# A change to a kernel

A Trainium2 kernel in Tile for eight cores. Each change is traced through the code before it is run; then its result is given, and at the end why.

## The inputs

From the reference program:

~~~python
D_MODEL = 2048
BATCH = 1
SEQ = 256
DEPTH = 1
N_META = 16
LEAD = 128
N_PAD = LEAD - N_META
MIX_WIDTH = D_MODEL
ATTN_HEADS = 8
ATTN_QK_DIM = 64
ATTN_V_DIM = 2 * ATTN_QK_DIM
ATTN_WIDTH = ATTN_HEADS * ATTN_V_DIM
DN_HEADS = 8
DN_DK = 128
DN_DV = 128
DN_WIDTH = DN_HEADS * DN_DV
CONV_K = 4
CHUNK = 64
Q_BLOCK = 128
FFN_HIDDEN = -(-8 * D_MODEL // (3 * 256)) * 256
EPS = 1e-6
NEG = -1e30
A_Q = ATTN_HEADS * 2 * ATTN_QK_DIM
A_K = ATTN_HEADS * 2 * ATTN_QK_DIM
A_V = ATTN_WIDTH
D_Q = DN_HEADS * DN_DK
D_K = DN_HEADS * DN_DK
D_V = DN_WIDTH
D_Z = DN_WIDTH
D_B = DN_HEADS
D_A = DN_HEADS
COL_SIZES = (A_Q, A_K, A_V, D_Q, D_K, D_V, D_Z, D_B, D_A)
SPLITS = tuple(int(s) for s in np.cumsum(COL_SIZES)[:-1])
IN_COLS = int(sum(COL_SIZES))
CONV_CH = D_Q + D_K + D_V
kernel_name = "hymba_diffattn_gdn_alibi_meta"
_drawn_inputs = setup_float32
def setup_float32(seed: int = 0) -> dict:
    key = jax.random.key(0)
    ks = jax.random.split(key, 20)
    f32 = jnp.float32
    def normal(k, shape, scale):
        return jax.random.normal(k, shape, f32) * scale
    def gain(k, shape):
        return 1.0 + 0.02 * jax.random.normal(k, shape, f32)
    dt = jnp.exp(jax.random.uniform(ks[13], (DEPTH, DN_HEADS), f32,
                                    math.log(1e-3), math.log(1e-1)))
    return {
        "x": normal(ks[0], (BATCH, SEQ, D_MODEL), 1.0),
        "meta_tokens": normal(ks[1], (N_META, D_MODEL), 1.0),
        "attn_norm_w": gain(ks[2], (DEPTH, D_MODEL)),
        "w_in": normal(ks[3], (DEPTH, D_MODEL, IN_COLS), D_MODEL ** -0.5),
        "q_norm_w": gain(ks[4], (DEPTH, ATTN_QK_DIM)),
        "k_norm_w": gain(ks[5], (DEPTH, ATTN_QK_DIM)),
        "lambda_q1": normal(ks[6], (DEPTH, ATTN_QK_DIM), 0.1),
        "lambda_k1": normal(ks[7], (DEPTH, ATTN_QK_DIM), 0.1),
        "lambda_q2": normal(ks[8], (DEPTH, ATTN_QK_DIM), 0.1),
        "lambda_k2": normal(ks[9], (DEPTH, ATTN_QK_DIM), 0.1),
        "subln_w": gain(ks[10], (DEPTH, ATTN_V_DIM)),
        "conv_w": normal(ks[11], (DEPTH, CONV_CH, CONV_K), CONV_K ** -0.5),
        "a_log": jnp.log(jax.random.uniform(ks[12], (DEPTH, DN_HEADS), f32, 1.0, 16.0)),
        "dt_bias": dt + jnp.log(-jnp.expm1(-dt)),
        "o_norm_w": gain(ks[14], (DEPTH, DN_DV)),
        "w_out": normal(ks[15], (DEPTH, MIX_WIDTH, D_MODEL), MIX_WIDTH ** -0.5),
        "ffn_norm_w": gain(ks[16], (DEPTH, D_MODEL)),
        "w_gate": normal(ks[17], (DEPTH, D_MODEL, FFN_HIDDEN), D_MODEL ** -0.5),
        "w_up": normal(ks[18], (DEPTH, D_MODEL, FFN_HIDDEN), D_MODEL ** -0.5),
        "w_down": normal(ks[19], (DEPTH, FFN_HIDDEN, D_MODEL), FFN_HIDDEN ** -0.5),
    }
def setup_float32(seed=0):
    import zlib
    import numpy as np
    out = dict(_drawn_inputs(seed))
    spreads = {}
    factors = {'q_norm_w': 6.302,
     'k_norm_w': 5.383,
     'lambda_q1': 4.22,
     'lambda_k2': 8.0,
     'subln_w': 4.808,
     'o_norm_w': 7.491,
     'ffn_norm_w': 4.589}
    for name, (base, spread) in spreads.items():
        noise = np.random.default_rng([zlib.crc32(name.encode()), seed]).standard_normal(out[name].shape)
        drawn = base * np.exp(spread * noise) if base else spread * noise
        out[name] = __import__('jax').numpy.asarray(drawn.astype(out[name].dtype))
    for name, factor in factors.items():
        out[name] = (out[name] * factor).astype(out[name].dtype)
    return out
def setup_inputs():
    return {k: jnp.asarray(v).astype(jnp.bfloat16) for k, v in setup_float32(0).items()}
~~~

## The kernel

This version passes the check below. Parts that the changes do not touch are left out, as marked.

~~~python
from contextlib import ExitStack
import numpy as np
import concourse.bass as bass
from concourse import mybir
F = mybir.ActivationFunctionType
OP = mybir.AluOpType
AX = mybir.AxisListType
BF = mybir.dt.bfloat16
F32 = mybir.dt.float32
F32R = mybir.dt.float32r
ALL = ("core_a", "core_b", "hbm")
NM = 16
NT = 272
KT = 16
HC = 704
NLV = 7
def input_shard_spec():
    col = (None, None, ALL)
    return {"w_out": col, "w_gate": col, "w_up": col, "w_down": col}
def _tables():
    import ml_dtypes
    i = np.arange(128)
    ident = np.eye(128)
    tg = (i[:, None] > i[None, :]).astype(np.float32)
    lev = []
    for s in range(1, NLV + 1):
# ... lines 27 to 29 left out
        lev.append((same & lo & hi).astype(np.float64))
    cb = np.concatenate([ident, tg] + lev, axis=1).astype(ml_dtypes.bfloat16)
    tok = np.arange(NT)
    bias = np.zeros((8, 128, 144 + 272))
# ... lines 34 to 46 left out
def kernel(tc, ins, outs):
    nc = tc.nc
    V, S, G, T, SP = nc.vector, nc.scalar, nc.gpsimd, nc.tensor, nc.sync
# ... lines 50 to 55 left out
    with ExitStack() as top:
# ... lines 57 to 59 left out
        NB = {"pj": 3, "s": 5}
        es = ExitStack()
        eb = es.enter_context(tc.sbuf_pool(name="eb", bufs=1))
        def st(shape, dt, name):
            return sb.tile(shape, dt, name=name)
        def ps(tag, dt=F32):
            return pp.tile([128, 512 if dt == F32 else 1024], dt, name="ps_" + tag + "L" + str(__import__("sys")._getframe(1).f_lineno), tag=tag, bufs=NB[tag])
        def drive(ready, chains):
            free, made = {}, dict(ready)
            hop = {"P": 0.2, "V": 0.14, "A": 0.14, "G": 0.14, "": 0.0}
            banks = [0.0] * NB["s"]
            def pull(g, late, t, last):
                try:
                    y = next(g)
                except StopIteration:
                    return None
                y = (y, "", "") if isinstance(y, str) else y + ("",) * (3 - len(y))
                o = y[0].rstrip("+-")
                io = y[0][len(o) :]
                return [g, late, t, last, o[0], float(o[1:]), io.count("+"), io.count("-"), y[1].split(), y[2].split()]
            live = [s for s in (pull(g, d, 0.0, "") for g, d in chains) if s]
            while live:
                best = None
                for j, (_, late, t, last, e, _, take, _, need, _) in enumerate(live):
                    if take > len(banks) or any(n not in made for n in need):
                        continue
                    t = max([t] + [made[n] for n in need]) + (hop[last] if last != e else 0.06)
                    t = max(t, free.get(e, 0.0))
                    if take:
                        t = max(t, sorted(banks)[take - 1] + 0.1)
                    if best is None or t + late < best[0] - 1e-9:
                        best = (t + late, j, t)
                assert best is not None, [s[8] for s in live]
                _, j, t = best
                g, late, _, _, e, d, take, give, _, sets = live[j]
                t += d
                banks = sorted(banks)[take:] + [t] * give
                free[e] = t
                for n in sets:
                    made[n] = t + (0.14 if e == "P" else 0.08)
                n = pull(g, late, t, e)
                if n is None:
                    live.pop(j)
                else:
                    live[j] = n
            return made
        S.preload_act_table_set("natural_log_exp_and_others")
        xT = eb.tile([128, KT, NT], BF, name="xT")
        S.dma_start_transpose(out=xT[:, :, 16:144], in_=ins["x"][0, 0:128, :])
        S.dma_start_transpose(out=xT[:, :, 144:272], in_=ins["x"][0, 128:256, :])
        pid = SP.partition_id()
        vt1 = st([16, 128], BF, "vt1")
        G.dma_start(out=vt1[:], in_=ins["attn_norm_w"][0].rearrange("(k p) -> k p", p=128))
        cb = st([128, 2 * 128], BF, "cb")
        G.dma_start(out=cb[:], in_=cb_d[:, 0:256])
        ident, tg = cb[:, 0:128], cb[:, 128:256]
        meta = eb.tile([16, 2048], BF, name="meta")
        G.dma_start(out=meta[:], in_=ins["meta_tokens"][:, :])
        w3 = ins["w_in"][0].rearrange("(k p) f -> p k f", p=128)
        def load_w(col, name, nq=2):
            t = eb.tile([128, KT, 128], BF, name=name)
            n = KT // nq
            for q in range(nq):
                SP.dma_start(
                    out=t[:, n * q : n * q + n, :], in_=w3[:, n * q : n * q + n, bass.ds(pid * 128 + col, 128)]
                )
            return t
        cw = st([128, 3, 4], BF, "cw")
        SP.dma_start(
            out=cw[:], in_=ins["conv_w"][0].rearrange("(c p) j -> p c j", c=3)[bass.ds(pid * 128, 128), :, :]
        )
        sel = st([16, 2], F32, "sel")
        SP.dma_start(out=sel[:], in_=sel_d[bass.ds(pid * 16, 16), :])
        vt2 = st([8, 128], BF, "vt2")
        SP.dma_start(
            out=vt2[0:2, :], in_=ins["ffn_norm_w"][0, bass.ds(pid * 256, 256)].rearrange("(k p) -> k p", p=128)
        )
        dtr = st([1, 2], BF, "dtr")
        V.memset(dtr[:], 0.0)
        SP.dma_start(out=dtr[:, 1:2], in_=ins["dt_bias"][0:1, bass.ds(pid, 1)])
        alog = st([128, 1], BF, "alog")
        SP.dma_start(out=alog[:], in_=ins["a_log"][0:1, bass.ds(pid, 1)].to_broadcast([128, 1]))
        for r, nm in ((2, "q_norm_w"), (3, "k_norm_w")):
            SP.dma_start(
                out=vt2[r : r + 1, :].rearrange("p (a f) -> p a f", a=2),
                in_=ins[nm][0:1, None, :].to_broadcast([1, 2, 64]),
# ... lines 146 to 151 left out
        wba = eb.tile([128, KT, 128], BF, name="wba")
        V.memset(wba[:, :, 16:128], 0.0)
        SP.dma_start(out=wba[:, :, 0:16], in_=w3[:, :, 7168:7184])
        PJ = ["dk", "dq", "dv", "k", "q", "z", "v"]
        COL = {"q": 0, "k": 1024, "v": 2048, "dq": 3072, "dk": 4096, "dv": 5120, "z": 6144}
        W = {}
        lev = eb.tile([128, NLV, 128], BF, name="lev")
        bias = st([128, 416], BF, "bias")
        par = st([128, 2], F32, "par")
        for i, nm in enumerate(PJ):
            W[nm] = load_w(COL[nm], "w_" + nm)
            if i == 2:
                SP.dma_start(out=lev[:], in_=cb_d[:, 256:].rearrange("p (s f) -> p s f", s=NLV))
            if i == 4:
                SP.dma_start(out=bias[:], in_=bias_d[bass.ds(pid * 128, 128), :])
        SP.dma_start(out=par[:], in_=par_d[bass.ds(pid, 1), :].to_broadcast([128, 2]))
        ones = st([128, 128], BF, "ones")
        V.memset(ones[:], 1.0)
# ... lines 170 to 186 left out
        for nm in ("dk", "dv", "dq"):
            xin[nm] = st([128, 3 + NT], BF, "xin_" + nm)
            V.memset(xin[nm][:, 0:3], 0.0)
        def warm(n):
            p = ps("s")
            for _ in range(n):
                T.matmul(p[:, 0:128], ones[:], ones[:], start=True, stop=True)
        warm(46)
        p = ps("s", BF)
        T.transpose(p[:, 0:16], vt1[:], ident[0:16, 0:16])
        vc1 = st([128, 16], F32, "vc1")
        V.tensor_copy(vc1[:], p[:, 0:16])
        p = ps("s", BF)
        for k in range(KT):
            T.transpose(p[:, 16 * k : 16 * k + 16], meta[:, 128 * k : 128 * k + 128], ident[0:16, 0:16])
        V.tensor_copy(xT[:, :, 0:16], p[:, 0:256].rearrange("p (k t) -> p k t", k=KT))
        xres = st([128, 2, 256], BF, "xres")
        SP.dma_start(out=xres[:], in_=xT[:, bass.ds(pid * 2, 2), 16:272])
        wo = st([128, KT, 256], BF, "wo")
        SP.dma_start(out=wo[:], in_=ins["w_out"][0].rearrange("(k p) f -> p k f", p=128))
        wg, wu = [], []
        g3 = ins["w_gate"][0].rearrange("(k p) f -> p k f", p=128)
        u3 = ins["w_up"][0].rearrange("(k p) f -> p k f", p=128)
        CH = ((0, 384), (384, 320))
        def load_gu(tg_, tu_, ch, qs_):
            c0, n = CH[ch]
            if len(wg) == ch:
                wg.append(tg_)
                wu.append(tu_)
            for q in qs_:
                SP.dma_start(out=wg[ch][:, 8 * q : 8 * q + 8, :], in_=g3[:, 8 * q : 8 * q + 8, c0 : c0 + n])
                SP.dma_start(out=wu[ch][:, 8 * q : 8 * q + 8, :], in_=u3[:, 8 * q : 8 * q + 8, c0 : c0 + n])
        GU0 = [st([128, KT, CH[0][1]], BF, f"w{c}0") for c in "gu"]
        load_gu(*GU0, 0, (0, 1))
        xw = eb.tile([128, KT, NT], BF, name="xw")
        TB = ((0, 16), (16, 128), (144, 128))
        dg = eb.tile([128, 3, 4, 128], BF, name="dg")
# ... lines 224 to 228 left out
        ident_f = st([128, 128], F32, "ident_f")
        G.tensor_copy(ident_f[:], ident)
        G.memset(leo[:, 128:256], 1.0)
        G.memset(leo0[:, 16:NT], 1.0)
        G.tensor_scalar(le, tg, -1.0, 1.0, op0=OP.mult, op1=OP.add)
        G.tensor_copy(leo0[:, 0:16], leo[0:16, 0:16])
        for c in (1, 2, 0):
            for j in range(4):
                G.tensor_scalar(dg[:, c, j, :], ident, cwf[:, c, j : j + 1], 1.0, op0=OP.mult, op1=OP.mult)
        def rsq(dst, src, scale, bias_ap, lbias=None):
            S.activation(dst, src, F.Ln, bias=bias_ap, scale=scale)
            if lbias is None:
                S.activation(dst, dst, F.Exp, scale=-0.5)
            else:
                S.activation(dst, dst, F.Exp, scale=-0.5, bias=lbias)
        rstd = st([128, NT], F32, "rstd")
        def norm_x():
            for g in range(8):
                yield "V0.4", "x", f"xw{g}"
                for j in range(2 * g, 2 * g + 2):
                    V.tensor_scalar(xw[:, j, :], xT[:, j, :], vc1[:, j : j + 1], None, op0=OP.mult)
        sumsq_t = {}
        epr = st([1, NT], F32R, "epr")
        def sumsq():
            sqs = sumsq_t
            for g in range(3):
                yield "A1.0", "x" + " add0" * (g == 2), f"sq{g}"
                sqs[g] = eb.tile([128, 4, NT], BF, name=f"sq{g % 2}")
                S.activation(sqs[g][:], xT[:, 4 * g : 4 * g + 4, :], F.Square)
        def sumsq3():
            yield "V0.6", "x xw7", "sq3"
            sumsq_t[3] = eb.tile([128, 4, NT], BF, name="sq3")
            V.tensor_tensor(sumsq_t[3][:], xT[:, 12:16, :], xT[:, 12:16, :], op=OP.mult)
        def sums():
            for g in range(2):
                yield "V0.6", ("sq0 sq1 xw3", "sq2 sq3")[g], f"add{g}"
                s0, s1 = sumsq_t[2 * g], sumsq_t[2 * g + 1]
                V.tensor_tensor(s1[:], s0[:], s1[:], op=OP.add)
                for j in range(4):
                    yield "P0.14" if g + j else "P0.14+"
                    if g + j == 0:
                        pss = ps("s")
# ... lines 271 to 282 left out
        PW = {nm: (W[nm], 16 if nm in "qz" else 0) for nm in PJ}
        pjt = {}
        def proj_ba():
            for k in range(KT):
                yield "P0.14" if k else "P0.14+", f"w_ba xw{k // 2}"
                if k == 0:
                    p = ps("s")
# ... lines 290 to 295 left out
            for c, (t0, n) in enumerate(TB):
                T.matmul(p[0:n, 2 * c : 2 * c + 2], baT[:, t0 : t0 + n], sel[:], start=True, stop=False)
                T.matmul(p[0:n, 2 * c : 2 * c + 2], ones[0:1, 0:n], dtr[:], start=False, stop=True)
            yield "V0.2-", "", "p_ba"
            V.tensor_copy(vb[0:16, 0, :], p[0:16, 0:2])
            V.tensor_copy(vb[:, 1:3, :], p[:, 2:6].rearrange("p (c f) -> p c f", c=2))
        def projections():
            for i, nm in enumerate(PJ):
                wait = f"p_{PJ[i - 3]}" if i >= 3 else ""
                w, lo = PW[nm]
                for k in range(KT):
                    yield "P0.14", f"w_{nm}{k // 8} xw{k // 2} {wait}", "pp_" + nm if k == KT - 1 else ""
                    if k == 0:
                        pjt[nm] = ps("pj")
                    T.matmul(pjt[nm][:, 0 : NT - lo], w[:, k, :], xw[:, k, lo:], start=(k == 0), stop=(k == KT - 1))
        def evict(nm, dst):
            yield "V0.36", f"rstd pp_{nm}", "p_" + nm
            V.tensor_tensor(dst, pjt[nm][:, 0 : NT - PW[nm][1]], rstd[:, PW[nm][1] :], op=OP.mult)
        def silu(e, m):
            yield "A0.32"
            S.activation(e, m, F.Exp, scale=-1.0)
            yield "A0.32"
            S.activation(e, e, F.Ln, bias=1.0)
            yield "A0.32"
            S.activation(e, e, F.Exp, scale=-1.0)
        def dn_conv(o, c, lo, name):
# ... lines 322 to 324 left out
            for j in range(4):
                yield "P0.14" if j else "P0.14+"
                if j == 0:
                    y = ps("s")
# ... lines 329 to 332 left out
            e = eb.tile([128, n], F32, name="e_" + name)
            yield from silu(e[:], m[:])
            if name == "dv":
                yield "G0.85"
                G.tensor_tensor(o[:], m[:], e[:], op=OP.mult)
            else:
                yield "V0.35"
                V.tensor_tensor(o[:], m[:], e[:], op=OP.mult)
        def l2n(o, s_, n, lbias, sets, name):
            q = st([128, n], BF, "sq_" + name)
            if name == "dq":
                yield "A0.28"
                S.activation(q[:], s_[:], F.Square)
            else:
                yield "V0.2"
                V.tensor_tensor(q[:], s_[:], s_[:], op=OP.mult)
# ... lines 349 to 352 left out
            r = eb.tile([128, n], F32, name="r_l2")
            S.activation(r[:], z[:, 0:n], F.Ln, bias=eps[:])
            yield "A0.32"
            if lbias is None:
                S.activation(r[:], r[:], F.Exp, scale=-0.5)
            else:
                S.activation(r[:], r[:], F.Exp, scale=-0.5, bias=lbias)
            yield "V0.35", "", sets
# ... lines 361 to 370 left out
        def dn_k():
            yield from dn_conv(ks, 1, 0, "dk")
            yield from l2n(kn, ks, NT, None, "kn", "dk")
        def decays():
# ... lines 375 to 385 left out
            yield "V0.45"
            V.scalar_tensor_tensor(gt[:], vb[:, :, 1], 0.0, nab[:], op0=OP.max, op1=OP.add)
            ghl = st([128, 3, 2], BF, "ghl")
            V.tensor_scalar(ghl[:, :, 0], gt[:], ea[:], None, op0=OP.mult)
            V.scalar_tensor_tensor(ghl[:, :, 1], gt[:], ea[:], ghl[:, :, 0], op0=OP.mult, op1=OP.subtract)
            yield "P1.4++"
            gr, gc = ps("s"), ps("s")
            T.matmul(gc[0:16, 0:2], le[0:16, 0:16], ghl[0:16, 0, :], start=True, stop=True)
            T.matmul(gc[:, 2:4], ones[0:16, :], ghl[0:16, 0, :], start=True, stop=False)
            T.matmul(gc[:, 2:4], le, ghl[:, 1, :], start=False, stop=True)
            T.matmul(gc[:, 4:6], ones[0:16, :], ghl[0:16, 0, :], start=True, stop=False)
            T.matmul(gc[:, 4:6], ones[:], ghl[:, 1, :], start=False, stop=False)
            T.matmul(gc[:, 4:6], le, ghl[:, 2, :], start=False, stop=True)
            for e in range(2):
                T.matmul(
                    gr[:, 0:NT], ghl[0:16, 0, e : e + 1].to_broadcast([16, 128]), leo0[:], start=(e == 0), stop=False
                )
                T.matmul(
                    gr[:, 16:NT], ghl[:, 1, e : e + 1].to_broadcast([128, 128]), leo[:], start=False, stop=False
                )
                T.matmul(
                    gr[:, 144:NT], ghl[:, 2, e : e + 1].to_broadcast([128, 128]), le, start=False, stop=(e == 1)
                )
            yield "A0.3"
# ... lines 410 to 413 left out
            ncol = st([128, 3], F32, "ncol")
            V.tensor_reduce(ncol[0:16, 0:1], gc[0:16, 0:2], axis=AX.X, op=OP.add, negate=True)
            V.tensor_reduce(
                ncol[:, 1:3], gc[:, 2:6].rearrange("p (b e) -> p b e", b=2), axis=AX.X, op=OP.add, negate=True
            )
            yield "V0.07", "", "beta"
            V.tensor_scalar(nbeta[:], beta[:], -1.0, None, op0=OP.mult)
            for d, n, c, lo, w in ((dec1, 128, 1, 16, "A0.35"), (dec2, 128, 2, 144, "A0.2"), (dec0, 16, 0, 0, "A0.35-")):
                yield w
                S.activation(d[:], gr[0:n, lo:NT], F.Relu, bias=ncol[0:n, c : c + 1])
                yield "A0.31" if c != 2 else "A0.2", "", f"dec{c}"
                S.activation(d[:], d[:], F.Exp, scale=-1.0)
            yield "G0.35"
# ... lines 427 to 433 left out
        us = [eb.tile([128, NLV, 128], BF, name=f"u{c}") for c in (1, 2)]
# ... lines 435 to 461 left out
        def inverse(u, n, levels, c):
            f = n / 128
            yield "V0.14", f"u{c}"
            x = wk.tile([n, 2, n], BF, name=f"inv{c}")
            V.tensor_tensor(x[:, 1, :], u[:, 0, :], ident[0:n, 0:n], op=OP.add)
            yield "P0.07+"
            q = ps("s", BF)
            T.transpose(q[0:n, 0:n], x[:, 1, :], ident[0:n, 0:n])
            yield "V0.13-"
            V.tensor_copy(x[:, 0, :], q[0:n, 0:n])
            for s in range(2, levels + 1):
                yield "P0.08+", f"v{c}" if s > 2 and c else ""
                q = ps("s")
                T.matmul(q[0:n, 0:n], u[:, s - 1, :], x[:, 0, :], start=True, stop=True)
                yield f"A{0.06 + 0.1 * f}-"
                y = wk.tile([n, n], BF, name=f"invy{c}")
                S.copy(y[:], q[0:n, 0:n])
                last = s == levels
                yield "P0.15+"
# ... lines 481 to 483 left out
                T.matmul(q[0:n, n : 2 * n], y[:], x[:, 1, :], start=True, stop=True)
                yield f"V{0.08 + 0.26 * f}-", "", f"t{c}" if last else ""
                x_ = x
                x = wk.tile([n, 2, n], BF, name=f"inv{c}")
                lo = n if last else 0
                V.tensor_tensor(
                    x[:].rearrange("p a b -> p (a b)")[:, lo:],
                    q[0:n, lo : 2 * n],
                    x_[:].rearrange("p a b -> p (a b)")[:, lo:],
                    op=OP.add,
                )
            xts[c] = x[:, 1, :]
# ... lines 496 to 524 left out
        def dn_v():
            yield from dn_conv(vs, 2, 0, "dv")
            yield "P0.4+"
            p = ps("s", BF)
            for c, (t0, n) in enumerate(TB):
                T.transpose(p[0:n, 128 * c : 128 * c + 128], vs[:, t0 : t0 + n], ident)
            yield "V0.33-", "", "v12"
            V.tensor_copy(v0[:], p[0:16, 0:128])
            V.tensor_copy(v12[:].rearrange("p a b -> p (a b)"), p[:, 128:384])
        wq8 = st([128, 1], F32, "wq8")
        nlam = st([128, 1], F32, "nlam")
        sub8 = st([128, 1], F32, "sub8")
        vc = st([128, 8], F32, "vc")
        ka = st([128, NT], F32R, "ka")
        qa = st([128, 256], F32R, "qa")
        osend = [st([128, 256], BF, f"osend{a}") for a in range(2)]
        def att_consts():
            yield "P0.05+", "vt2"
            p = ps("s", BF)
            T.transpose(p[:, 0:8], vt2[:], ident[0:8, 0:8])
            yield "V0.75-"
            V.tensor_copy(vc[:], p[:, 0:8])
            V.tensor_scalar(wq8[:], vc[:, 2:3], 0.125, None, op0=OP.mult)
            lam = st([128, 1], F32, "lam")
            V.tensor_tensor(lam[:], vc[:, 6:7], vc[:, 7:8], op=OP.mult)
            lam2 = st([128, 2], F32, "lam2")
            V.tensor_scalar(lam2[:], mlo[:], lam[:], None, op0=OP.mult)
            V.tensor_scalar(sub8[:], vc[:, 4:5], 0.8, None, op0=OP.mult)
            yield "P0.05+"
            p = ps("s")
            T.matmul(p[:, 0:2], ones_f[:], lam2[:], start=True, stop=True)
            yield "A0.06-"
            S.activation(lam2[:], p[:, 0:2], F.Exp)
            yield "V0.27", "", "vc"
            V.tensor_tensor(nlam[:], lam2[:, 1:2], lam2[:, 0:1], op=OP.subtract)
            V.tensor_scalar(nlam[:], nlam[:], -0.2, None, op0=OP.add)
        def qk_norm(n, name):
            raw = lambda: pjt[name][:, 0:n]
            yield "A0.37", "pp_" + name
            q = st([128, n], BF, "sqn_" + name)
            S.activation(q[:], raw(), F.Square)
            yield "P0.3+", "epr"
            z = ps("s")
            T.matmul(z[:, 0:n], blk[:], q[:], start=True, stop=False)
            T.matmul(z[:, 0:n], ones_f[0:1, :].bitcast(F32R), epr[:, NT - n :], start=False, stop=True)
            yield "A0.37-"
            rr = eb.tile([128, n], F32, name="rr_" + name)
            S.activation(rr[:], z[:, 0:n], F.Ln, scale=1.0 / 64)
            yield "A0.32"
            S.activation(rr[:], rr[:], F.Exp, scale=-0.5)
            yield "V0.41", "vc", "p_" + name
            dst, w = (ka, vc[:, 3:4]) if name == "k" else (qa, wq8[:])
            V.scalar_tensor_tensor(dst[:], raw(), w, rr[:], op0=OP.mult, op1=OP.mult)
        pts = {}
        prs = {}
        asum = [st([128, 2], F32, f"asum{h}") for h in range(2)]
        def scores(h, m):
            nk = 144 + 128 * h
            yield f"P{nk * 0.001}+", "bias p_q p_k"
            s_ = ps("s")
            T.matmul(s_[:, 0:nk], ident, bias[:, 144 * h : 144 * h + nk], start=True, stop=False)
            T.matmul(
                s_[:, 0:nk],
                qa[64 * m : 64 * m + 64, 128 * h : 128 * h + 128],
                ka[64 * m : 64 * m + 64, 0:nk],
                start=False,
                stop=True,
            )
            yield f"V{0.07 + nk / 1000}"
            mx = st([128, 1], F32, f"mx{h}{m}")
            V.tensor_reduce(mx[:], s_[:, 0:nk], axis=AX.X, op=OP.max, negate=True)
            yield f"A{0.2 + nk / 1000}-", "", f"e{h}{m}"
            e = st([128, nk], F32, f"pexp{h}{m}")
            S.activation(e[:], s_[:, 0:nk], F.Exp, bias=mx[:], accum_out=asum[h][:, m : m + 1])
            prs[h, m] = e
        def softmax(h):
            nk = 144 + 128 * h
            sm = asum[h]
            yield "V0.35", f"e{h}0 e{h}1 vc"
            pr = [prs[h, 0], prs[h, 1]]
            V.reciprocal(sm[:], sm[:])
# ... lines 606 to 609 left out
            pm = st([128, nk], BF, f"pm{h}")
            V.scalar_tensor_tensor(pm[:], pr[0][:], sm[:, 0:1], pr[1][:], op0=OP.mult, op1=OP.add)
            yield f"P{0.3 + 0.1 * h}+"
            q = ps("s", BF)
            T.transpose(q[0:16, 0:128], pm[:, 0:16], ident)
            for c in range(h + 1):
                T.transpose(q[:, 128 + 128 * c : 256 + 128 * c], pm[:, 16 + 128 * c : 144 + 128 * c], ident)
            yield "A0.16"
            pt0 = st([16, 128], BF, f"pt0{h}")
            S.copy(pt0[:], q[0:16, 0:128])
            yield f"V{0.13 + 0.07 * h}-"
            pt = st([128, 128 + 128 * h], BF, f"pt{h}")
            V.tensor_copy(pt[:], q[:, 128 : 256 + 128 * h])
            yield f"P{0.14 + 0.07 * h}+", "va"
            po = ps("s")
            T.matmul(po[:, 0:128], va[0:16, 0, :], pt0[:], start=True, stop=False)
            for c in range(h + 1):
                T.matmul(po[:, 0:128], va[:, 1 + c, :], pt[:, 128 * c : 128 * c + 128], start=False, stop=(c == h))
            yield "A0.16"
            q = st([128, 128], BF, f"sq_oa{h}")
            S.activation(q[:], po[:, 0:128], F.Square)
            yield "P0.07"
            T.matmul(po[:, 256:384], ones[:], q[:], start=True, stop=True)
            yield "A0.25"
            rr = st([128, 128], F32, f"rr_oa{h}")
            S.activation(rr[:], po[:, 256:384], F.Ln, bias=eps[:], scale=1.0 / 128)
            yield "A0.2"
            S.activation(rr[:], rr[:], F.Exp, scale=-0.5)
            yield "V0.26-"
            V.scalar_tensor_tensor(osend[0][:, 128 * h : 128 * h + 128], po[:, 0:128], sub8[:], rr[:], op0=OP.mult, op1=OP.mult)
            yield "V0.0", "", f"oa{h}"
        def att_v():
            yield from evict("v", vT[:])
            yield "P0.4+"
            p = ps("s", BF)
            for c, (t0, n) in enumerate(TB):
                T.transpose(p[0:n, 128 * c : 128 * c + 128], vT[:, t0 : t0 + n], ident)
            yield "A0.4-", "", "va"
            S.copy(va[0:16, 0, :], p[0:16, 0:128])
            S.copy(va[:, 1:3, :].rearrange("p a b -> p (a b)"), p[:, 128:384])
        gz = st([128, 256], F32, "gz")
        def z_gate():
            yield from evict("z", zr[:])
            yield "V0.2", "vc"
            V.tensor_scalar(zr[:], zr[:], -40.0, None, op0=OP.max)
            e = eb.tile([128, 256], F32, name="e_dk")
            yield from silu(e[:], zr[:])
            yield "V0.4", "", "gz"
            V.scalar_tensor_tensor(gz[:], zr[:], vc[:, 5:6], e[:], op0=OP.mult, op1=OP.mult)
        ys = {}
        tt = [st([128, 128], F32, f"t_od{h}") for h in range(2)]
        def dn_out():
            yield "P0.05+", "t0 v12"
            q = ps("s")
            T.matmul(q[0:16, 0:128], xts[0], v0[:], start=True, stop=True)
            yield "A0.17-"
            y0 = st([16, 128], BF, "y0")
            S.copy(y0[:], q[0:16, 0:128])
            ys[0] = y0
            for h in range(2):
                yield "P0.2+"
                q = ps("s")
                T.matmul(q[:, 0:128], w0[:, 16 + 128 * h : 144 + 128 * h], ys[0][:], start=True, stop=(h == 0))
                if h == 1:
                    T.matmul(q[:, 0:128], w1[:, 128:256], ys[1][:], start=False, stop=True)
                yield "V0.2-"
                r_ = st([128, 128], BF, f"rhs{h}")
                V.tensor_tensor(r_[:], q[:, 0:128], v12[:, h, :], op=OP.add)
                yield "P0.07+", f"t{h + 1}"
                q = ps("s")
                T.matmul(q[:, 0:128], xts[1 + h], r_[:], start=True, stop=True)
                yield "A0.16-", "", f"y{h + 1}"
                y = st([128, 128], BF, f"y{h + 1}")
                S.copy(y[:], q[:, 0:128])
                ys[1 + h] = y
        def dn_o(h):
            yield "P0.2+", f"aa{h} y{h + 1}"
            po = ps("s")
            T.matmul(po[:, 0:128], ys[0][:], a0[:, 128 * h : 128 * h + 128], start=True, stop=False)
            T.matmul(po[:, 0:128], ys[1][:], a1[:, 128 * h : 128 * h + 128], start=False, stop=(h == 0))
            if h == 1:
                T.matmul(po[:, 0:128], ys[2][:], a2[:], start=False, stop=True)
            yield "A0.16"
            q = st([128, 128], BF, f"sq_od{h}")
            S.activation(q[:], po[:, 0:128], F.Square)
            yield "P0.07"
            T.matmul(po[:, 256:384], ones[:], q[:], start=True, stop=True)
            yield "A0.25"
            rr = st([128, 128], F32, f"rr_od{h}")
            S.activation(rr[:], po[:, 256:384], F.Ln, bias=eps[:], scale=1.0 / 128)
            yield "A0.2"
            S.activation(rr[:], rr[:], F.Exp, scale=-0.5)
            yield "V0.2-"
            V.tensor_tensor(tt[h][:], po[:, 0:128], rr[:], op=OP.mult)
            yield "V0.2", "gz"
            V.tensor_tensor(osend[1][:, 128 * h : 128 * h + 128], tt[h][:], gz[:, 128 * h : 128 * h + 128], op=OP.mult)
            yield "V0.0", "", f"od{h}"
        ready = dict(x=15.2, w_ba=16.4, sel=15.5, vt2=23.5, bias=32.0)
        LD, t = [], 16.3
        for i in range(len(PJ)):
            t += 2.92 + (i == 3) * 0.67 + (i == 5) * 0.45
            LD.append(t)
        for nm, t in zip(PJ, LD):
            ready[f"w_{nm}0"] = t - 1.46
            ready[f"w_{nm}1"] = t
        PE, ACT, DVE = mybir.EngineType.PE, mybir.EngineType.Activation, mybir.EngineType.DVE
        with tc.manual_schedule(engines={PE, ACT, DVE}):
            warm(30)
            chains = [
                (norm_x(), 0.1),
                (sumsq(), 0),
                (sumsq3(), 0),
                (sums(), 0),
                (proj_ba(), 0.05),
                (decays(), 0.05),
                (dn_k(), 0),
                (lower(), 0),
                (inverse(us[0], 128, 7, 1), 0.05),
                (inverse(us[1], 128, 7, 2), 0.05),
                (inverse(u0, 16, 4, 0), 0.05),
                (dn_out(), 0),
                (qk_norm(NT, "k"), 0),
                (qk_norm(256, "q"), 0.05),
                (dn_q(), 0),
                (dn_v(), 0.05),
                (dn_o(0), 0.05),
                (dn_o(1), 0.1),
                (projections(), 0),
                (scores(0, 0), 0),
                (scores(0, 1), 0),
                (scores(1, 0), 0.05),
                (scores(1, 1), 0.05),
                (att_consts(), 0.05),
                (att_v(), 0.05),
                (softmax(0), 0.1),
                (softmax(1), 0.05),
                (z_gate(), 0.05),
            ]
            made = drive(ready, chains)
        rs_ = [st([128, 8, 256], BF, f"og{a}") for a in range(2)]
        h2a = [st([128, 8, 258], BF, f"h2a{h}") for h in range(2)]
        shared = [t[:] for t in rs_ + h2a]
        es.close()
        lb = es.enter_context(tc.sbuf_pool(name="lb", bufs=1, reuse_waits="tile"))
        fin = [lb.tile([128, 8, 256], BF, name=f"fin{h}") for h in range(2)]
        hA = [lb.tile([128, 8, 3, 128], BF, name=f"hA{h}") for h in range(2)]
        hB = [lb.tile([128, 8, 3, 128], BF, name=f"hB{h}") for h in range(2)]
        shared += [t[:] for t in fin + hA + hB]
        GU1 = [lb.tile([128, KT, CH[1][1]], BF, name=f"w{c}1") for c in "gu"]
        wd = lb.tile([128, 8, 5, 256], BF, name="wd")
        wdl = lb.tile([128, 4, 256], BF, name="wdl")
        with tc.collective(replica_groups=[list(range(8))], shared_outs=shared, sems=12) as cc:
            sems = list(cc.sems)
            def bcast(dst, src, pat):
                sm = sems.pop(0)
                n = cc.remote_dma_broadcast_einops(dst[:], src[:], remote_sem=sm, repeat=pat)
                cc.wait_inc(sm, n, acquire=[dst[:]])
            stack = es.enter_context(ExitStack())
            stack.enter_context(tc.manual_schedule(engines={PE, ACT, DVE, mybir.EngineType.SP}))
            first = sorted((0, 1), key=lambda a: max(made[f"o{'ad'[a]}{h}"] for h in range(2)))
            for a in first:
                bcast(rs_[a], osend[a], "R p t -> S p R t")
            warm(30)
            ph = [ps("s") for _ in range(2)]
            def oproj(h, c, rs):
                for i in rs:
                    a, r = first[i // 8], i % 8
                    T.matmul(
                        ph[h][:, 128 * c : 128 * c + 128],
                        wo[:, 8 * a + r, 128 * c : 128 * c + 128],
                        rs_[a][:, r, 128 * h : 128 * h + 128],
                        start=(i == 0 and c == 0),
                        stop=(i == 15 and c == 1),
                    )
            h2f = [st([128, 2, 128], F32, f"h2f{h}") for h in range(2)]
            pk = [st([128, 258], BF, f"pk{h}") for h in range(2)]
            sq = [wk.tile([128, 2, 128], BF, name="sq_h2") for h in range(2)]
            def residual(h):
                V.tensor_tensor(
                    h2f[h][:],
                    ph[h][:, 0:256].rearrange("p (c t) -> p c t", c=2),
                    xres[:, :, 128 * h : 128 * h + 128],
                    op=OP.add,
                )
                S.activation(sq[h][:], h2f[h][:], F.Square)
                for c in range(2):
                    V.tensor_scalar(
                        pk[h][:, 128 * c : 128 * c + 128], h2f[h][:, c, :], vc[:, c : c + 1], None, op0=OP.mult
                    )
            def pack(h):
                z = ps("s")
                for c in range(2):
                    T.matmul(z[:, 0:1], sq[h][:, c, :], ones[:, 0:1], start=(c == 0), stop=(c == 1))
                V.tensor_copy(pk[h][:, 256:257], z[:, 0:1])
                V.tensor_tensor(pk[h][:, 257:258], z[:, 0:1], pk[h][:, 256:257], op=OP.subtract)
                bcast(h2a[h], pk[h], "R p f -> S p R f")
            for h in range(2):
                for c in range(2):
                    oproj(h, c, range(8))
            for c in range(2):
                oproj(0, c, range(8, 16))
            residual(0)
            oproj(1, 0, range(8, 16))
            oproj(1, 1, range(8, 12))
            pack(0)
            oproj(1, 1, range(12, 16))
            residual(1)
            pack(1)
            for t in GU1:
                for q in range(2):
                    G.tensor_copy(t[:, 8 * q, 0:1], pk[1][:, 0:1])
            load_gu(*GU1, 1, (0, 1))
            d3 = ins["w_down"][0].rearrange("(r c) f -> r c f", r=8)
            for r in range(8):
                SP.dma_start(out=wd[:, r], in_=d3[r, 0:640, :].rearrange("(j p) f -> p j f", p=128))
            d2 = ins["w_down"][0].rearrange("(a b c) f -> b c a f", a=4, b=2)
            for e in range(2):
                SP.dma_start(out=wdl[64 * e : 64 * e + 64], in_=d2[e, 640:704])
            h2t = []
            for h in range(2):
                q = ps("s")
                for c in range(2):
                    T.transpose(q[:, 128 * c : 128 * c + 128], h2f[h][:, c, :], ident_f[:])
                t = st([128, 256], F32, f"h2t{h}")
                V.tensor_copy(t[:], q[:, 0:256])
                h2t.append(t)
            warm(20)
            r2s = []
            for h in range(2):
                ss = st([128, 1], F32, f"ss{h}")
                V.tensor_reduce(ss[:], h2a[h][:, :, 256:258], axis=AX.XY, op=OP.add)
                r2 = st([128, 1], F32, f"r2{h}")
                rsq(r2[:], ss[:], 1.0 / 2048, eps[:])
                r2s.append(r2)
            def gate_up(ch, h, ks_, pg, pu):
                n = CH[ch][1]
                for k in ks_:
                    l = h2a[h][:, k // 2, 128 * (k % 2) : 128 * (k % 2) + 128]
                    T.matmul(pg[:, 0:n], l, wg[ch][:, k, :], start=(k == 0), stop=(k == KT - 1))
                    T.matmul(pu[:, 0:n], l, wu[ch][:, k, :], start=(k == 0), stop=(k == KT - 1))
            def act_mul(ch, h, pg, pu):
                n = CH[ch][1]
                sg = wk.tile([128, 384], F32, name="sg")
                S.activation(sg[:, 0:n], pg[:, 0:n], F.Silu, scale=r2s[h][:])
                hd = wk.tile([128, 384], BF, name="hd")
                V.scalar_tensor_tensor(hd[:, 0:n], pu[:, 0:n], r2s[h][:], sg[:, 0:n], op0=OP.mult, op1=OP.mult)
                if ch == 1:
                    V.tensor_scalar(hd[:, 320:384], hd[:, 256:320], par[:, 1:2], None, op0=OP.mult)
                    V.tensor_scalar(hd[:, 256:320], hd[:, 256:320], par[:, 0:1], None, op0=OP.mult)
                return hd
            def send(ch, h, hd):
                q = ps("s", BF)
                for j in range(3):
                    T.transpose(q[:, 128 * j : 128 * j + 128], hd[:, 128 * j : 128 * j + 128], ident)
                t = st([128, 3, 128], BF, f"t{'AB'[ch]}{h}")
                V.tensor_copy(t[:].rearrange("p a b -> p (a b)"), q[:, 0:384])
                bcast((hA, hB)[ch][h], t, "R p a t -> S p R a t")
            prev = None
            for ch in range(2):
                for h in range(2):
                    pg, pu = ps("pj"), ps("s")
                    gate_up(ch, h, range(0, 6), pg, pu)
                    if prev:
                        send(*prev)
                    gate_up(ch, h, range(6, 16), pg, pu)
                    prev = (ch, h, act_mul(ch, h, pg, pu))
            def down_a(h, po):
                for r in range(8):
                    for j in range(3):
                        T.matmul(
                            po[:, 0:256], hA[h][:, r, j, :], wd[:, r, j, :], start=(r == 0 and j == 0), stop=False
                        )
            def down_b(h, po):
                hC = lb.tile([128, 4, 128], BF, name=f"hC{h}")
                pairs = hB[h][:].rearrange("p (a b) j t -> p a b j t", b=2)
                V.tensor_tensor(hC[:], pairs[:, :, 0, 2, :], pairs[:, :, 1, 2, :], op=OP.add)
                for r in range(8):
                    for j in range(2):
                        T.matmul(po[:, 0:256], hB[h][:, r, j, :], wd[:, r, 3 + j, :], start=False, stop=False)
                for a in range(4):
                    T.matmul(po[:, 0:256], hC[:, a, :], wdl[:, a, :], start=False, stop=(a == 3))
                ft = st([128, 256], BF, f"ft{h}")
                V.tensor_tensor(ft[:], po[:, 0:256], h2t[h][:], op=OP.add)
                bcast(fin[h], ft, "R p f -> S p R f")
                SP.dma_start(
                    out=out[0, 128 * h : 128 * h + 128, :].rearrange("p (r f) -> p r f", r=8), in_=fin[h][:]
                )
            po = [ps("s"), ps("s")]
            down_a(0, po[0])
            send(*prev)
            down_b(0, po[0])
            down_a(1, po[1])
            down_b(1, po[1])
            stack.close()
        es.close()
~~~

## The check

Each version is built for the chip and then run in the instruction-level simulator with its race detector on. The run must end, and the outputs must be finite and agree with the reference within bounds. A version can fail by a data race, a semaphore race, a deadlock, NaN or inf, wrong values, a read of memory that it has not written, or a refusal by the build. The simulator fills memory that was never written with NaN and refuses most reads of bytes that still belong to an earlier tile. Tile gives a tile its slot at its first write; tiles of one tag take their slots in the order in which the code first writes them, while other ready work may be reordered; a deadlock over slots is found when the kernel is built.

## Change 1, to the kernel above

~~~diff
--- before.py
+++ after.py
@@ -747,7 +747,7 @@
             ]
             made = drive(ready, chains)
         rs_ = [st([128, 8, 256], BF, f"og{a}") for a in range(2)]
-        h2a = [st([128, 8, 258], BF, f"h2a{h}") for h in range(2)]
+        h2a = [st([128, 8, 129], F32, f"h2a{h}") for h in range(2)]
         shared = [t[:] for t in rs_ + h2a]
         es.close()
         lb = es.enter_context(tc.sbuf_pool(name="lb", bufs=1, reuse_waits="tile"))
@@ -778,41 +778,38 @@
                         ph[h][:, 128 * c : 128 * c + 128],
                         wo[:, 8 * a + r, 128 * c : 128 * c + 128],
                         rs_[a][:, r, 128 * h : 128 * h + 128],
-                        start=(i == 0 and c == 0),
+                        start=False,
                         stop=(i == 15 and c == 1),
                     )
             h2f = [st([128, 2, 128], F32, f"h2f{h}") for h in range(2)]
-            pk = [st([128, 258], BF, f"pk{h}") for h in range(2)]
+            pk = [st([128, 129], F32, f"pk{h}") for h in range(2)]
+            pkb = [t[:].bitcast(BF) for t in pk]
             sq = [wk.tile([128, 2, 128], BF, name="sq_h2") for h in range(2)]
             def residual(h):
-                V.tensor_tensor(
-                    h2f[h][:],
-                    ph[h][:, 0:256].rearrange("p (c t) -> p c t", c=2),
-                    xres[:, :, 128 * h : 128 * h + 128],
-                    op=OP.add,
-                )
-                S.activation(sq[h][:], h2f[h][:], F.Square)
+                r = ph[h][:, 0:256].rearrange("p (c t) -> p c t", c=2)
+                S.activation(sq[h][:], r, F.Square)
                 for c in range(2):
-                    V.tensor_scalar(
-                        pk[h][:, 128 * c : 128 * c + 128], h2f[h][:, c, :], vc[:, c : c + 1], None, op0=OP.mult
-                    )
+                    V.tensor_scalar(pkb[h][:, 128 * c : 128 * c + 128], r[:, c, :], vc[:, c : c + 1], None, op0=OP.mult)
             def pack(h):
                 z = ps("s")
                 for c in range(2):
                     T.matmul(z[:, 0:1], sq[h][:, c, :], ones[:, 0:1], start=(c == 0), stop=(c == 1))
-                V.tensor_copy(pk[h][:, 256:257], z[:, 0:1])
-                V.tensor_tensor(pk[h][:, 257:258], z[:, 0:1], pk[h][:, 256:257], op=OP.subtract)
+                V.tensor_copy(pk[h][:, 128:129], z[:, 0:1])
                 bcast(h2a[h], pk[h], "R p f -> S p R f")
+                S.copy(h2f[h][:].rearrange("p c t -> p (c t)"), ph[h][:, 0:256])
             for h in range(2):
-                for c in range(2):
-                    oproj(h, c, range(8))
-            for c in range(2):
-                oproj(0, c, range(8, 16))
+                T.matmul(ph[h][:, 0:256], ident, xres[:, :, 128 * h : 128 * h + 128], start=True, stop=False)
+            oproj(0, 0, range(8))
+            oproj(0, 1, range(8))
+            oproj(1, 0, range(8))
+            oproj(0, 0, range(8, 16))
+            oproj(0, 1, range(8, 16))
             residual(0)
-            oproj(1, 0, range(8, 16))
-            oproj(1, 1, range(8, 12))
+            oproj(1, 1, range(8))
+            oproj(1, 0, range(8, 10))
             pack(0)
-            oproj(1, 1, range(12, 16))
+            oproj(1, 0, range(10, 16))
+            oproj(1, 1, range(8, 16))
             residual(1)
             pack(1)
             for t in GU1:
@@ -826,25 +823,25 @@
             for e in range(2):
                 SP.dma_start(out=wdl[64 * e : 64 * e + 64], in_=d2[e, 640:704])
             h2t = []
-            for h in range(2):
+            def residual_t(h):
                 q = ps("s")
                 for c in range(2):
                     T.transpose(q[:, 128 * c : 128 * c + 128], h2f[h][:, c, :], ident_f[:])
                 t = st([128, 256], F32, f"h2t{h}")
                 V.tensor_copy(t[:], q[:, 0:256])
                 h2t.append(t)
-            warm(20)
+            warm(6)
             r2s = []
             for h in range(2):
                 ss = st([128, 1], F32, f"ss{h}")
-                V.tensor_reduce(ss[:], h2a[h][:, :, 256:258], axis=AX.XY, op=OP.add)
+                V.tensor_reduce(ss[:], h2a[h][:, :, 128:129], axis=AX.XY, op=OP.add)
                 r2 = st([128, 1], F32, f"r2{h}")
                 rsq(r2[:], ss[:], 1.0 / 2048, eps[:])
                 r2s.append(r2)
             def gate_up(ch, h, ks_, pg, pu):
                 n = CH[ch][1]
                 for k in ks_:
-                    l = h2a[h][:, k // 2, 128 * (k % 2) : 128 * (k % 2) + 128]
+                    l = h2a[h][:, k // 2, 64 * (k % 2) : 64 * (k % 2) + 64].bitcast(BF)
                     T.matmul(pg[:, 0:n], l, wg[ch][:, k, :], start=(k == 0), stop=(k == KT - 1))
                     T.matmul(pu[:, 0:n], l, wu[ch][:, k, :], start=(k == 0), stop=(k == KT - 1))
             def act_mul(ch, h, pg, pu):
@@ -871,6 +868,9 @@
                     gate_up(ch, h, range(0, 6), pg, pu)
                     if prev:
                         send(*prev)
+                    else:
+                        residual_t(0)
+                        residual_t(1)
                     gate_up(ch, h, range(6, 16), pg, pu)
                     prev = (ch, h, act_mul(ch, h, pg, pu))
             def down_a(h, po):
@@ -890,10 +890,14 @@
                     T.matmul(po[:, 0:256], hC[:, a, :], wdl[:, a, :], start=False, stop=(a == 3))
                 ft = st([128, 256], BF, f"ft{h}")
                 V.tensor_tensor(ft[:], po[:, 0:256], h2t[h][:], op=OP.add)
-                bcast(fin[h], ft, "R p f -> S p R f")
-                SP.dma_start(
-                    out=out[0, 128 * h : 128 * h + 128, :].rearrange("p (r f) -> p r f", r=8), in_=fin[h][:]
-                )
+                n = 64 if h else 128
+                for t in range(0, 128, n):
+                    bcast(fin[h][t : t + n], ft[t : t + n], "R p f -> S p R f")
+                for t in range(0, 128, n):
+                    SP.dma_start(
+                        out=out[0, 128 * h + t : 128 * h + t + n, :].rearrange("p (r f) -> p r f", r=8),
+                        in_=fin[h][t : t + n],
+                    )
             po = [ps("s"), ps("s")]
             down_a(0, po[0])
             send(*prev)
~~~

### Trace

1. Hunks in order.
 - `h2a`: `[128, 8, 258]` BF becomes `[128, 8, 129]` F32, and its view enters `shared`.
 - `oproj` loses its start flag. `pk` becomes `[128, 129]` F32 with a BF view `pkb`. `residual` reads PSUM directly. `pack` sends one F32 sum and copies `ph[h]` to `h2f[h]` on ScalarE. Two identity matmuls seed `ph`, and the `oproj` order changes.
 - The `h2t` loop becomes `residual_t`, `warm(20)` becomes `warm(6)`, the reduce reads column 128, and the stationary operand becomes a 64-word slice bitcast to BF.
 - `residual_t(0)` and `residual_t(1)` are called inside the first gate/up pass, in the `else`.
 - The final send for h=1 is split into two partition halves, with two sends and two output DMAs.

2. Sizes and indices of `h2a` and `pk`.
 - Row bytes of `pk`: 258·2 = 516 before, 129·4 = 516 after. `h2a`: 8·516 = 4128 both times, so no space grows.
 - `pkb[h]` has 258 BF columns. `residual` writes 0:128 (bytes 0–255) and 128:256 (bytes 256–511). `V.tensor_copy(pk[h][:, 128:129], z[:, 0:1])` writes bytes 512–515. All 516 bytes are written before `bcast(h2a[h], pk[h], ...)`.
 - Reader: k=0 takes words 0:64 of row 0, which is BF columns 0–127. k=1 takes words 64:128. k=7 takes row 3, words 64:128. k=15 takes row 7, words 64:128. These are the earlier columns `128 * (k % 2)`, giving a `[128, 128]` bf16 stationary operand at a 4-byte-aligned start.
 - The reduce covers `[128, 8, 1]` over XY into `[128, 1]` F32. The old hi/lo pair stood for the same sum, so the F32 value is at least as accurate.

3. Does the F32 view of packed BF pairs alter data anywhere? The send has F32 on both sides, hence no cast. The other reader is `G.tensor_copy(t[:, 8 * q, 0:1], pk[1][:, 0:1])`, which now converts one F32 word to BF. That word's upper half is a finite bf16, so the word is finite. The target column lies inside `wg[1]` and `wu[1]`, which `load_gu(*GU1, 1, (0, 1))` overwrites whole: q=0 covers k 0–7 and q=1 covers k 8–15. The converted value never reaches a matmul.

4. Accumulation without `start` in `oproj`.
 - For each h, `T.matmul(ph[h][:, 0:256], ident, xres[...], start=True, stop=False)` precedes every `oproj` on that bank. The Trainium skill's PSUM page says a first matmul clears the bank's bits over the written quadrants, then overwrites and sets the bits of its own columns. Output is 128 partitions × columns 0:256, so all bits are set where `oproj` writes 0:128 (c=0) and 128:256 (c=1); each then adds.
 - `ph[0]` and `ph[1]` are two live tiles, so neither start clears the other's bits. No other start lands in them while they live.
 - Coverage for h=0: c=0 over 0–7 then 8–15, c=1 over 0–7 then 8–15. For h=1: c=0 over 0–7, 8–9, 10–15; c=1 over 0–7, 8–15. Each index occurs once. The stop falls at i=15, c=1, the last matmul of each bank in both orders.
 - Identity times bf16 `xres` in fp32 gives `xres` exactly. With `ident` as stationary, output partition p column 128·c+t is `xres[p, c, 128h+t]`, matching the old `(c t)` rearrangement. Same sum, different order of addition.

5. Is the seed operand legal? Both inputs are bf16 in SBUF, moving count 2·128 = 256 ≤ 512, output 1 KiB in one bank. The moving pattern steps 256 then 1 along the free dimension, inside the row of 512. `xres` is filled by `SP.dma_start(out=xres[:], ...)` far earlier, and Tile draws the read-after-write edge. The output is written flat against a three-dimensional moving pattern with the same element count; nothing printed forbids it.

6. New PSUM readers. In `residual`, `S.activation(sq[h][:], r, F.Square)` and two `V.tensor_scalar` calls read the same bank, and `S.copy(h2f...)` reads it again. The skill's PSUM page says even ScalarE and VectorE reads collide in one bank and quadrant. Can they overlap? Tile tracks bank overlap and serializes any two engines on one bank within a tensor; Square, both scalar multiplies and the copy are all on tile `ph[h]`. The same tracking orders them after the last `oproj`. PE work during `residual(0)` goes to `ph[1]`, another bank. Each VectorE instruction has a single PSUM tensor input, and its scalar `vc` is in SBUF.

7. `h2f` is now written only by the copy in `pack(h)`, all 256 columns through the flat view. Its remaining reader is `residual_t(h)`, called after both `pack` calls, so nothing reads it unwritten. Its contents equal the old sum: the PSUM total includes `xres`.

8. Slots of tag `s` (five). First-write order: warm, `ph[0]`, `ph[1]`, z0, z1, the `warm(6)` tile, pu(0,0), q for h=0, q for h=1, pu(0,1). Could a reuse wait on something behind it?
 - `ph[0]` is released after its ScalarE copy. ScalarE order is Square 0, copy 0, Square 1, copy 1, then the `rsq` pair: each copy needs only PE work already queued and the VectorE scalar multiplies of `ph[h]` traced before it.
 - z tiles are released by the VectorE copy in `pack`. VectorE order is scale 0, copy z0, scale 1, copy z1, then `ss` reductions, then the two `h2t` copies, then `act_mul`. The reductions wait for `h2a`, whose sends follow `pack` and do not depend on later PE work.
 - At `residual_t` live tiles are pu(0,0) and two q tiles: three of five. q is freed before `act_mul` on VectorE, so no cycle forms. `pj` is untouched.

9. The `else` runs only for `prev is None`, i.e. ch=0, h=0; afterwards `prev` is a non-empty tuple. `h2t` receives two entries in order 0, 1 before `down_b(0, ...)` reads `h2t[0]`. Fewer warm matmuls remove no wait.

10. Semaphores. Sends: `rs_` 2, `h2a` 2, hidden A/B 4, final 1 + 2 = 11. `sems=12` gives one each, so `sems.pop(0)` never meets an empty list, and no two sends share a semaphore; a wait for one half cannot be met by the other half.

11. Final halves. h=0: n=128, one trip, as before. h=1: n=64, t=0 and t=64. `fin[1][0:64]` and `fin[1][64:128]` with `ft` slices are disjoint; `dst[:]` on a slice keeps it. Each send has `wait_inc(sm, n, acquire=[dst[:]])` on exactly its half, where that `n` is the send's own return inside `bcast`. Output rows are 128–191 and 192–255, with `fin[1][t : t + n]` the matching source. `ft` is written wholly before either send. Placing both sends before both output DMAs is not a cycle.

12. Weighing. No fault was found. The riskiest new access is `oproj` with `start=False` onto the identity seed; it closes on `T.matmul(ph[h][:, 0:256], ident, ..., start=True, stop=False)` covering exactly the accumulated columns first. What remains open is only whether the builder accepts the size-changing bitcast, the flat output of the seed matmul and the half-partition broadcast; no printed line speaks against them. Forecast: the version should pass.

Verdict before the run: it passes the check (chance of passing: 83 in 100).

### Result

The version passed the check.

## Why change 1 passed

A near version produced NaN or inf:

~~~text
concourse.bass_interp.WorkerFailure: Worker process crashed during simulation: 1 (exit code 1), 2 (exit code 1), 3 (exit code 1), 4 (exit code 1), 5 (exit code 1), 6 (exit code 1), 7 (exit code 1), 8 (exit code 1)
Worker 1 raised bass_rust.NonfiniteError: pk0_1055 has 2 nan elements, 0.006056201550387597%
(The other workers' errors are in this exception's `raised`, and on stderr.)
~~~

From that version to this one:

~~~diff
--- before.py
+++ after.py
@@ -748,5 +748,5 @@
             made = drive(ready, chains)
         rs_ = [st([128, 8, 256], BF, f"og{a}") for a in range(2)]
-        h2a = [st([128, 8, 258], BF, f"h2a{h}") for h in range(2)]
+        h2a = [st([128, 8, 129], F32, f"h2a{h}") for h in range(2)]
         shared = [t[:] for t in rs_ + h2a]
         es.close()
@@ -783,5 +783,6 @@
                     )
             h2f = [st([128, 2, 128], F32, f"h2f{h}") for h in range(2)]
-            pk = [st([128, 258], BF, f"pk{h}") for h in range(2)]
+            pk = [st([128, 129], F32, f"pk{h}") for h in range(2)]
+            pkb = [t[:].bitcast(BF) for t in pk]
             sq = [wk.tile([128, 2, 128], BF, name="sq_h2") for h in range(2)]
             def residual(h):
@@ -789,10 +790,10 @@
                 S.activation(sq[h][:], r, F.Square)
                 for c in range(2):
-                    V.tensor_scalar(pk[h][:, 128 * c : 128 * c + 128], r[:, c, :], vc[:, c : c + 1], None, op0=OP.mult)
+                    V.tensor_scalar(pkb[h][:, 128 * c : 128 * c + 128], r[:, c, :], vc[:, c : c + 1], None, op0=OP.mult)
             def pack(h):
                 z = ps("s")
                 for c in range(2):
                     T.matmul(z[:, 0:1], sq[h][:, c, :], ones[:, 0:1], start=(c == 0), stop=(c == 1))
-                V.tensor_copy(pk[h][:, 256:258].bitcast(F32), z[:, 0:1])
+                V.tensor_copy(pk[h][:, 128:129], z[:, 0:1])
                 bcast(h2a[h], pk[h], "R p f -> S p R f")
                 S.copy(h2f[h][:].rearrange("p c t -> p (c t)"), ph[h][:, 0:256])
@@ -834,5 +835,5 @@
             for h in range(2):
                 ss = st([128, 1], F32, f"ss{h}")
-                V.tensor_reduce(ss[:], h2a[h][:, :, 256:258].bitcast(F32), axis=AX.XY, op=OP.add)
+                V.tensor_reduce(ss[:], h2a[h][:, :, 128:129], axis=AX.XY, op=OP.add)
                 r2 = st([128, 1], F32, f"r2{h}")
                 rsq(r2[:], ss[:], 1.0 / 2048, eps[:])
@@ -841,5 +842,5 @@
                 n = CH[ch][1]
                 for k in ks_:
-                    l = h2a[h][:, k // 2, 128 * (k % 2) : 128 * (k % 2) + 128]
+                    l = h2a[h][:, k // 2, 64 * (k % 2) : 64 * (k % 2) + 64].bitcast(BF)
                     T.matmul(pg[:, 0:n], l, wg[ch][:, k, :], start=(k == 0), stop=(k == KT - 1))
                     T.matmul(pu[:, 0:n], l, wu[ch][:, k, :], start=(k == 0), stop=(k == KT - 1))
~~~

The easiest place to break was the sum of squares that travels in the same row as the bf16 data. In the near version `pk` was a bf16 tile, and the fp32 sum was written by `V.tensor_copy(pk[h][:, 256:258].bitcast(F32), z[:, 0:1])`. Its two 16-bit halves then belong to a tile whose declared type is bf16. The low half of an fp32 word holds arbitrary mantissa bits; where the eight bits in the exponent's place are all ones, that half reads as a bf16 NaN, or as inf if the seven bits below them are all zero.

The message fits: `pk0_1055` has 2 nan elements at 0.00606 percent, and 2 of 128·258 = 33024 is 0.00606 percent, so the tile was counted as bf16 elements. They are two partitions' low halves: the other 256 columns hold the same bf16 values in the version that passed, and the upper half of a finite fp32 sum is a finite bf16. The numbers themselves were sound.

Here `pk = [st([128, 129], F32, ...)]` makes the sum one real fp32 element, written by `V.tensor_copy(pk[h][:, 128:129], z[:, 0:1])`. The bf16 pairs seen as fp32 words take their exponent from the upper bf16, which is finite, so no word is NaN or inf. `pkb` and the `.bitcast(BF)` on the matmul operand restore the bf16 reading. The rule, that finiteness is judged in the dtype of the view through which an operand is read, fits the element count in the message: the send reads `src[:]` of `pk` without a bitcast, so in the near version as bf16.

On a chip. No chip run of this version is shown, and a pass in the simulator leaves that open.

The trace in hindsight. The forecast was right. Steps 2 and 4 decided it: all 516 bytes of a row are written before the send, and the identity seed covers columns 0:256 before any `start=False` matmul. Step 3 came nearest to the near version's fault, noting that a packed word's "upper half is a finite bf16", but applied it only to the GpSimd copy, not to the finiteness check on `pk` and `h2a`.

Step 10 counts correctly: 2 + 2 + 4 + 3 = 11 sends against 12 semaphores. The pass settles the doubts of step 12: the size-changing bitcast, the flat seed output and the half-partition broadcast are accepted.

To carry over. When an fp32 value is packed into a tile with bf16 data, check the finiteness of every element in the dtype of each view through which it is read: a read through a bf16 view exposes the fp32 low half as a possible NaN, while a read of finite bf16 pairs through an fp32 view stays finite.
